# A change to a kernel

A Trainium2 kernel in raw Bass. Each change is traced through the code before it is run; then its result is given, and at the end why.

## The inputs

From the reference program:

~~~python
D_MODEL = 1024
BATCH = 1
SEQ = 1024
DEPTH = 1
DEC_BATCH = 8
DEC_SEQ = 4
PAST_LEN = 4096
PAGE_SIZE = 128
N_MEM = 256
EPS = 1e-6
A_HEADS = 8
A_KV_HEADS = 2
A_GROUP = A_HEADS // A_KV_HEADS
A_HD = 64
WINDOW = 128
A_BLOCK = 128
N_BUCKETS = 32
MAX_DISTANCE = 128
B_HEADS = 4
B_DK = 64
B_DV = 128
B_RANK = 16
B_TAU = 16.0
B_CHUNK = 64
C_HEADS = 4
C_HD = 128
P_HEADS = 8
P_NKEYS = 128
P_DKEY = 256
P_TOPK = 16
P_EXPERTS = P_NKEYS * P_NKEYS
P_BLOCK = 256
A_W = A_HEADS * A_HD
A_KVW = A_KV_HEADS * A_HD
B_KW = B_HEADS * B_DK
B_VW = B_HEADS * B_DV
C_W = C_HEADS * C_HD
N_BRANCH = 3
IN_SIZES = (A_W, A_KVW, A_KVW, B_KW, B_KW, B_VW, B_RANK, B_VW, C_W, N_BRANCH * D_MODEL)
IN_OFFSETS = [int(o) for o in np.cumsum(IN_SIZES)[:-1]]
IN_WIDTH = int(sum(IN_SIZES))
kernel_name = 'hybrid_swa_gla_mem_peer_step'
~~~

The reference program's inputs, by name, type and shape:

~~~text
x_prompt: float32 [1, 1024, 1024]
x_sample: float32 [8, 4, 1024]
mem_prompt: float32 [1, 256, 1024]
cache_win_k: float32 [1, 8, 128, 2, 64]
cache_win_v: float32 [1, 8, 128, 2, 64]
state_gla: float32 [1, 8, 4, 64, 128]
cache_mem_k: float32 [1, 8, 256, 4, 128]
cache_mem_v: float32 [1, 8, 256, 4, 128]
norm1_g: float32 [1, 1024]
w_in: float32 [1, 1024, 5904]
b_gates: float32 [1, 3072]
a_qnorm_g: float32 [1, 64]
a_knorm_g: float32 [1, 64]
a_sinks: float32 [1, 8]
rel_bias: float32 [32, 8]
b_gate_w2: float32 [1, 16, 256]
b_gate_b: float32 [1, 256]
b_gn_g: float32 [1, 128]
c_qnorm_g: float32 [1, 128]
c_knorm_g: float32 [1, 128]
mem_norm_g: float32 [1, 1024]
w_mem_kv: float32 [1, 1024, 1024]
w_br_a: float32 [1, 512, 1024]
w_br_b: float32 [1, 512, 1024]
w_br_c: float32 [1, 512, 1024]
w_out: float32 [1, 1024, 1024]
norm2_g: float32 [1, 1024]
peer_wq: float32 [1, 1024, 2048]
peer_k1: float32 [1, 128, 128]
peer_k2: float32 [1, 128, 128]
peer_u: float32 [1, 16384, 1024]
peer_v: float32 [1, 16384, 1024]
~~~

## The kernel

This version passes the check below. Parts that the changes do not touch are left out, as marked.

~~~python
from contextlib import ExitStack
# ... lines 2 to 7 stand in the diff
AX = mybir.AxisListType.X
P = 128
D = 1024
KT = D // P
TP, NB, TS = 1024, 8, 4
T = TP + NB * TS
NMEM = 256
TM = T + NMEM
CH = T // 3
CHUNKS = [(c * CH, (c + 1) * CH) for c in range(3)]
# ... lines 18 to 20 left out
QA, KA, QB, KB, RB, QC, NF = 0, 4, 5, 7, 9, 13, 17
WIN = 128
WK = WIN + TS
EXT = 384
# ... lines 25 to 31 stand in the diff
        self.eng, self.sem, self.n = eng, sem, count
    def __call__(self, ins):
        ins.then_inc(self.sem, 1)
        self.n += 1
        self.eng.wait_ge(self.sem, self.n)
class Mem:
# ... lines 38 to 43 stand in the diff
        @block.sync
        def _(sp):
            n = 0
            def load(dst, src):
                nonlocal n
                sp.dma_start(dst, src).then_inc(loaded, 16)
# ... lines 50 to 52 left out
            load(m.norm2[:], d["norm2_g"])
            load(m.memg[:], d["mem_norm_g"])
            for half in range(2):
                load(m.qg[64 * half:64 * half + 64, :], d["a_qnorm_g"])
                load(m.kg[64 * half:64 * half + 64, :], d["a_knorm_g"])
# ... lines 58 to 63 left out
            for kv in range(2):
                src = bass.AP(tensor=d["a_sinks"].tensor, offset=4 * kv, ap=[[1, 4], [0, 32], [1, 1]])
# ... lines 66 to 68 left out
            sp.wait_ge(loaded, n)
        @block.vector
        def _(dve):
            dve.memset(m.ones[:], 1.0)
            dve.memset(m.eps[:], EPS)
            dve.memset(m.one[:], 1.0)
def bias_by_distance(nc, m, d, sem):
    with ExitStack() as ctx:
        ext = ctx.enter_context(nc.sbuf_tensor("ext", [8, EXT], F32))
        cleared, picked, ready, out, back = (sem(f"bias_{x}") for x in ("cleared", "picked", "ready", "out", "back"))
        with nc.Block() as block:
            @block.tensor
            def _(pe):
                pe.matmul(m.ps[0:8, 0, 0:WIN], m.relb[:], m.const[0:32, C_HOT:C_HOT + WIN],
                          start=True, stop=True).then_inc(picked, 1)
            @block.vector
            def _(dve):
                dve.memset(ext[:], NEG).then_inc(cleared, 1)
                dve.wait_ge(cleared, 1)
                dve.wait_ge(picked, 1)
                dve.tensor_copy(ext[:, P:P + WIN], m.ps[0:8, 0, 0:WIN]).then_inc(ready, 1)
            @block.sync
            def _(sp):
                sp.wait_ge(ready, 1)
                sp.dma_start(d["skew"], ext[:].unsqueeze(1).broadcast_to([8, P, EXT])).then_inc(out, 16)
                sp.wait_ge(out, 16)
                for h in range(8):
                    src = bass.AP(tensor=d["skew"].tensor, offset=h * P * EXT + P - 1, ap=[[EXT - 1, P], [1, 2 * P]])
                    sp.dma_start(m.bias[:, h // 4, h % 4, :], src).then_inc(back, 16)
                    src = bass.AP(tensor=d["skew"].tensor, offset=h * P * EXT + P - 1,
                                  ap=[[0, NB], [EXT - 1, TS], [1, WK]])
                    g = h % 4
                    sp.dma_start(m.bias_s[32 * g:32 * g + 32, h // 4, :], src).then_inc(back, 16)
                sp.wait_ge(back, 16 * 16)
def norm_features(nc, m, sem, tag, src, dst, parts, loads):
    width = src.shape[2]
    spans = [(a, min(a + CH, width)) for a in range(0, width, CH)]
# ... lines 106 to 124 stand in the diff
                act.wait_ge(summed, KT)
                for b, (a, z) in enumerate(spans):
                    act.activation(root[:, a:z], m.ps[:, b, 0:z - a], ACT.Sqrt, bias=m.eps[:, 0:1],
                                   scale=1.0 / D).then_inc(rooted, 1)
            @block.tensor
            def _(pe):
                for k in range(KT):
                    pe.wait_ge(squared, k + 1)
                    for b, (a, z) in enumerate(spans):
                        mm = pe.matmul(m.ps[:, b, 0:z - a], m.ones[:], sq[:, k % 2, a:z],
                                       start=(k == 0), stop=(k == KT - 1))
                    mm.then_inc(summed, 1)
            @block.vector
            def _(dve):
                dve.wait_ge(rooted, len(spans))
                dve.reciprocal(root[:], root[:]).then_inc(inv, 1)
                dve.wait_ge(inv, 1)
                for k in range(KT):
# ... lines 143 to 148 stand in the diff
        wv = ctx.enter_context(nc.sbuf_tensor("wmv", [P, KT, 512], F32))
        k_loaded, v_loaded, done, kept = (sem(f"mkv_{x}") for x in ("k_loaded", "v_loaded", "done", "kept"))
        with nc.Block() as block:
            @block.sync
            def _(sp):
                sp.dma_start(wk[:], d["w_mk"]).then_inc(k_loaded, 16)
                sp.dma_start(wv[:], d["w_mv"]).then_inc(v_loaded, 16)
            @block.tensor
            def _(pe):
                pe.wait_ge(k_loaded, 16)
                for h in range(4):
                    for k in range(KT):
                        mm = pe.matmul(m.ps[:, h, 0:NMEM], wk[:, h, k, :], m.xn[:, k, T:TM], start=(k == 0),
                                       stop=(k == KT - 1))
                    mm.then_inc(done, 1)
                pe.wait_ge(v_loaded, 16)
# ... lines 165 to 170 left out
            def _(act):
# ... lines 172 to 174 left out
                for c in range(2):
                    act.wait_ge(done, 5 + c)
                    act.copy(m.mv[:, c, :], m.ps[:, 4 + c, :]).then_inc(kept, 1)
                act.wait_ge(kept, 2)
                act.dma_start(d["out_mv"].rearrange("(c n) e -> n c e", c=2), m.mv[:]).then_inc(m.stored, 16)
def project(nc, m, d, sem):
    with ExitStack() as ctx:
# ... lines 182 to 184 left out
        w_loaded = [sem("w_loaded0"), sem("w_loaded1")]
# ... lines 186 to 242 left out
def norm_heads(nc, m, d, sem):
    blk, ones = m.const[:, C_BLK:C_BLK + P], m.ones[:]
# ... lines 245 to 251 left out
        def _(sp):
            sp.dma_start(d["out_wk"], m.f[:, KA, TP - WIN:TP]).then_inc(m.stored, 16)
            sp.dma_start(d["out_mk"], m.mk[:]).then_inc(m.stored, 16)
def norm_units(nc, m, sem, tag, units):
    with ExitStack() as ctx:
        sq = ctx.enter_context(nc.sbuf_tensor(f"{tag}_sq", [P, 4, CH], F32))
        rt = ctx.enter_context(nc.sbuf_tensor(f"{tag}_rt", [P, 4, CH], F32))
        squared, summed, rooted, inverted, scaled = (
            sem(f"{tag}_{x}") for x in ("squared", "summed", "rooted", "inverted", "scaled"))
        with nc.Block() as block:
            @block.scalar
            def _(act):
                for u in range(len(units) + 2):
# ... lines 265 to 270 left out
                    if v >= 0:
# ... lines 272 to 275 left out
                        act.activation(rt[:, v % 4, 0:w], m.ps[:, v % 8, 0:w], ACT.Sqrt, bias=m.eps[:, 0:1],
                                       scale=1.0 / units[v][2]).then_inc(rooted, 1)
            @block.tensor
            def _(pe):
                for u, (x, ones, _, _) in enumerate(units):
                    w = x.shape[1]
                    pe.wait_ge(squared, u + 1)
                    if u >= 8:
                        pe.wait_ge(rooted, u - 7)
                    pe.matmul(m.ps[:, u % 8, 0:w], ones, sq[:, u % 4, 0:w], start=True, stop=True).then_inc(summed, 1)
            @block.vector
            def _(dve):
                for u, (x, _, _, gain) in enumerate(units):
                    w = x.shape[1]
                    dve.wait_ge(rooted, u + 1)
                    dve.reciprocal(rt[:, u % 4, 0:w], rt[:, u % 4, 0:w]).then_inc(inverted, 1)
                    dve.wait_ge(inverted, u + 1)
                    dve.scalar_tensor_tensor(x, x, gain[:, 0:1], rt[:, u % 4, 0:w], ALU.mult,
                                             ALU.mult).then_inc(scaled, 1)
def attend_prompt(nc, m, sem, windowed):
    tag = "win" if windowed else "mem"
    units = [(n, kv) for n in range(BLK) for kv in range(2)] if windowed else [(n, 0) for n in range(BLK)]
    scale = 64 ** -0.5 if windowed else P ** -0.5
    ident = m.const[:, C_ID:C_ID + P]
    with ExitStack() as ctx:
# ... lines 301 to 303 left out
        scored, based, chained, maxed, expd, normed, turned, pt_kept, summed, kept = (
            sem(f"{tag}_{x}") for x in
            ("scored", "based", "chained", "maxed", "expd", "normed", "turned", "pt_kept", "summed", "kept"))
        MAXI, NMAX, SUM, SINK, INV = range(5)
        def lo(n):
            return P if windowed and n == 0 else 0
        with nc.Block() as block:
# ... lines 311 to 354 left out
            def _(dve):
                chain = Chain(dve, chained)
                for u in range(len(units) + 1):
                    if u < len(units):
# ... lines 359 to 361 left out
                        raw = m.ps[:, 2 * (u % 2):2 * (u % 2) + 2, :].rearrange("p b (j k) -> p (b j) k", j=2)[:, :, a:256]
# ... lines 363 to 421 left out
    scale = P ** -0.5
# ... lines 423 to 429 left out
        v_loaded, scored, chained, maxed, expd, normed, turned, pt_kept, summed = (
            sem(f"sm_{x}") for x in
            ("v_loaded", "scored", "chained", "maxed", "expd", "normed", "turned", "pt_kept", "summed"))
# ... lines 433 to 486 left out
            def _(act):
                act.wait_ge(maxed, 1)
                act.activation(s[:], s[:], ACT.Exp, bias=st[:, 1:2], scale=scale, accum_out=st[:, 2:3]).then_inc(expd, 1)
                act.wait_ge(turned, 1)
                act.copy(pt, m.ps[:, 4:8, :].rearrange("p b (i r) -> p (b i) r", i=4)).then_inc(pt_kept, 1)
                act.wait_ge(summed, 2)
                act.copy(m.f[:, QC:QC + 4, TP:T], m.ps[:, 0, 0:P].rearrange("p (h r) -> p h r", h=4))
def attend_window_samples(nc, m, d, sem):
    scale = 64 ** -0.5
# ... lines 496 to 503 left out
        loaded, keys, chained, scored, maxed, expd, normed, turned, pt_kept, summed = (
            sem(f"sw_{x}") for x in
            ("loaded", "keys", "chained", "scored", "maxed", "expd", "normed", "turned", "pt_kept", "summed"))
        with nc.Block() as block:
            @block.sync
            def _(sp):
                sp.dma_start(kk[:, :, 0:WIN], d["win_k"]).then_inc(loaded, 16)
                sp.dma_start(cv[:], d["win_v"].rearrange("b s c -> s b c")).then_inc(loaded, 16)
                sp.wait_ge(loaded, 32)
                sp.wait_ge(keys, 2)
                sp.dma_start(d["out_wks"], kk[:, :, TS:WK]).then_inc(m.stored, 16)
                sp.wait_ge(m.stored, m.stores - 16)
# ... lines 516 to 588 left out
            def _(sp):
                sp.dma_start(scan[:], d["scan"].broadcast_to([P, T])).then_inc(scan_loaded, 16)
            @block.tensor
            def _(pe):
                for j in range(2):
                    for c, (a, e) in enumerate(CHUNKS):
                        pe.matmul(m.ps[:, 3 * j + c, 0:CH], m.w2[:, j * P:j * P + P], m.lr[:, a:e],
                                  start=True, stop=True).then_inc(zed, 1)
# ... lines 597 to 619 left out
        spans = [(0, TP // GC, GC, GC // 2 - 1), (TP, NB, TS, 1)]
# ... lines 621 to 679 left out
        def _(act):
            for t in range(NT):
                r = tile_rows(t)
                act.wait_ge(turned, t + 1)
                act.copy(g.kt[0:r, t, :], m.ps[0:r, t % 8, 0:256]).then_inc(kept, 1)
# ... lines 685 to 791 left out
            def _(sp):
                sp.wait_ge(advanced, 1 + 2 * BLK)
                sp.dma_start(d["out_sp"], state[:, (2 * BLK) % 3]).then_inc(m.stored, 16)
                sp.wait_ge(m.stored, m.stores)
def gla_samples(nc, m, g, d, sem):
    with ExitStack() as ctx:
# ... lines 798 to 800 left out
        loaded, scored, masked, inner, outer, copied, split, updated, advanced, out = (
# ... lines 802 to 876 left out
            def _(act):
                act.wait_ge(inner, 1)
                act.wait_ge(outer, 1)
                for e, dst in enumerate((g.aq, g.kl)):
                    ins = act.copy(dst[:, :, cols], m.ps[:, 2, e * 64:e * 64 + 64].rearrange("p (j t) -> p j t", j=2))
                ins.then_inc(copied, 1)
def finish_gla(nc, m, g, d, sem):
    units = [((g.aq, g.kl)[h % 2][:, h // 2, a:z], m.ones[:], P, m.gng) for h in range(4) for a, z in CHUNKS]
    norm_units(nc, m, sem, "glan", units)
    sig, gated = sem("silu_sigmoid"), sem("silu_gated")
# ... lines 887 to 890 left out
            def _(act):
                for h in range(4):
                    if h >= 2:
                        act.wait_ge(gated, h - 1)
                    act.activation(x[:, h % 2], m.f[:, RB + h, :], ACT.Sigmoid).then_inc(sig, 1)
            @block.vector
            def _(dve):
                for h in range(4):
                    dve.wait_ge(sig, h + 1)
                    r = m.f[:, RB + h, :]
                    chain_in = dve.tensor_tensor(r, r, x[:, h % 2], ALU.mult)
                    chain_in.then_inc(gated, 1)
                    dve.wait_ge(gated, h + 1)
                    dve.tensor_tensor(r, r, (g.aq, g.kl)[h % 2][:, h // 2, :], ALU.mult)
def merge(nc, m, d, sem):
    first = (QA, RB, QC)
    with ExitStack() as ctx:
        w = ctx.enter_context(nc.sbuf_tensor("wm_ring", [P, 2, 36, P], F32))
        sg = ctx.enter_context(nc.sbuf_tensor("merge_sg", [P, 4, CH], F32))
        loaded = [sem("wm_loaded0"), sem("wm_loaded1")]
        done, gated, added, multiplied = (sem(f"merge_{x}") for x in ("done", "gated", "added", "multiplied"))
        units = [(j, c, r) for j in range(KT) for c in range(3) for r in range(3)]
        with nc.Block() as block:
            @block.sync
            def _(sp):
                for j in range(KT):
                    if j >= 2:
                        sp.wait_ge(done, 9 * (j - 1))
                    sp.dma_start(w[:, j % 2], d["w_m"][j]).then_inc(loaded[j % 2], 16)
# ... lines 920 to 937 left out
            def _(act):
                for u, (j, c, r) in enumerate(units):
# ... lines 940 to 944 left out
                    act.activation(sg[:, u % 4], m.ps[:, 2 * (u % 4), 0:CH], ACT.Sigmoid,
                                   bias=m.gates_b[:, j, r:r + 1]).then_inc(gated, 1)
            @block.vector
            def _(dve):
                for u, (j, c, r) in enumerate(units):
# ... lines 950 to 953 left out
                    dve.tensor_tensor(x, sg[:, u % 4], m.ps[:, 2 * (u % 4) + 1, 0:CH], ALU.mult).then_inc(multiplied, 1)
                    dve.wait_ge(multiplied, u + 1)
                    if r:
                        dve.tensor_tensor(dst, dst, x, ALU.add).then_inc(added, 1)
                        dve.wait_ge(added, adds(u))
def project_out(nc, m, d, sem):
    with ExitStack() as ctx:
        w = ctx.enter_context(nc.sbuf_tensor("wo_ring", [P, 2, KT, P], F32))
        x_loaded = sem("wo_x_loaded")
        loaded = [sem("wo_loaded0"), sem("wo_loaded1")]
        done, added = sem("wo_done"), sem("wo_added")
        with nc.Block() as block:
            @block.sync
            def _(sp):
                for n in range(KT):
                    if n >= 2:
                        sp.wait_ge(done, 3 * (n - 1))
                    sp.dma_start(w[:, n % 2], d["w_out"][n]).then_inc(loaded[n % 2], 16)
                    if n == 0:
                        sp.dma_start(m.x2[:], d["x"][:, :, 0:T]).then_inc(x_loaded, 16)
            @block.tensor
            def _(pe):
                for n in range(KT):
                    pe.wait_ge(loaded[n % 2], 16 * (n // 2 + 1))
                    for c, (a, z) in enumerate(CHUNKS):
                        u = 3 * n + c
                        if u >= 8:
                            pe.wait_ge(added, u - 7)
                        for k in range(KT):
                            mm = pe.matmul(m.ps[:, u % 8, 0:CH], w[:, n % 2, k, :], m.h[:, k, a:z], start=(k == 0),
# ... lines 984 to 986 left out
            def _(dve):
                dve.wait_ge(x_loaded, 16)
                for n in range(KT):
                    for c, (a, z) in enumerate(CHUNKS):
                        u = 3 * n + c
                        dve.wait_ge(done, u + 1)
                        dve.tensor_tensor(m.x2[:, n, a:z], m.x2[:, n, a:z], m.ps[:, u % 8, 0:CH], ALU.add).then_inc(added, 1)
def choose_experts(nc, m, d, sem):
    NEGK = -3e38
# ... lines 996 to 1002 stand in the diff
        top = sb("ptop", [P, 2, NT, TOPK])
        idx = sb("pidx", [P, 2, NT, TOPK], U32)
        idf = sb("pidf", [P, 2, NT, TOPK])
        cand = sb("pcand", [P, NT, TOPK, TOPK])
        best = sb("pbest", [P, NT, TOPK])
        expo = sb("pexpo", [P, NT, TOPK])
        pos = sb("ppos", [P, NT, TOPK], U32)
# ... lines 1010 to 1017 stand in the diff
        with nc.Block() as block:
            def exp_gates(act, h):
                act.wait_ge(centred, h + 1)
                act.activation(expo[:], expo[:], ACT.Exp).then_inc(expd, 1)
            def gate_sums(h, dve, step, after):
                step(dve.tensor_reduce(tot[:], expo[:], AX, ALU.add))
                after(0)
                step(dve.reciprocal(tot[:], tot[:]))
                after(0)
                step(dve.tensor_tensor(m.gate[:, :, h * TOPK:h * TOPK + TOPK], expo[:],
                                       tot[:].unsqueeze(2).broadcast_to([P, NT, TOPK]), ALU.mult))
                after(0)
            @block.sync
# ... lines 1031 to 1049 stand in the diff
                    for g in range(3):
                        u = 3 * n + g
                        if u >= 2:
                            pe.wait_ge(sc_kept, u - 1)
                        for t in range(4 * g, min(4 * g + 4, NT)):
                            r = tile_rows(t)
                            mm = pe.matmul(m.ps[0:r, 6 + u % 2, (t % 4) * NK:(t % 4) * NK + NK],
                                           q[:, n % 2, t * P:t * P + r], keys[:, n % 2, :], start=True, stop=True)
                        mm.then_inc(scored, 1)
                queries(0)
                pe.wait_ge(keys_loaded, 16)
                for n in range(2 * HEADS):
# ... lines 1062 to 1069 stand in the diff
                    for g in range(3):
                        u = 3 * n + g
                        act.wait_ge(scored, u + 1)
                        r, k = (P, 4) if g < 2 else (T - TP, 1)
                        act.copy(sc[0:r, n % 2, 4 * g:4 * g + k, :],
                                 m.ps[0:r, 6 + u % 2, 0:k * NK].rearrange("p (t k) -> p t k", k=NK)).then_inc(sc_kept, 1)
                def keep_queries(n):
                    act.wait_ge(projected, n + 1)
                    if n >= 2:
                        act.wait_ge(scored, 3 * (n - 1))
# ... lines 1080 to 1087 stand in the diff
                    if n % 2 and n >= 3:
                        exp_gates(act, n // 2 - 1)
                exp_gates(act, HEADS - 1)
# ... lines 1091 to 1156 left out
def build_gate_matrix(nc, m, d, sem):
    with ExitStack() as ctx:
        def sb(name, shape, dt=F32):
            return ctx.enter_context(nc.sbuf_tensor(name, shape, dt))
# ... lines 1161 to 1166 left out
        stored = [sem("gm_stored0"), sem("gm_stored1")]
# ... lines 1168 to 1171 left out
            def _(pe):
                for s in range(3):
                    for t in range(NT):
                        r, u = tile_rows(t), s * NT + t
                        if u >= 8:
                            pe.wait_ge(t_kept, u - 7)
                        pe.transpose(m.ps[:, u % 8, 0:r], srcs[s][0:r, t, :],
                                     m.const[0:r, C_ID:C_ID + r]).then_inc(turned, 1)
            @block.scalar
            def _(act):
                for s in range(3):
                    for t in range(NT):
                        r, u = tile_rows(t), s * NT + t
                        act.wait_ge(turned, u + 1)
                        act.copy(turned_in[:, s, t * P:t * P + r], m.ps[:, u % 8, 0:r]).then_inc(t_kept, 1)
        GROUPS = TBG // 4
        with nc.Block() as block:
            @block.vector
            def _(dve):
                def group(g, first, q):
# ... lines 1192 to 1206 left out
            def _(pe):
                def group(g, first, q):
                    pe.wait_ge(made, g + 1)
                    if not first:
                        pe.wait_ge(copied, g - 1)
                    for i in range(4):
                        mm = pe.matmul(m.ps[:, q, i * P:i * P + P], hot[:, 4 * q + i, :], wgt[:, 4 * q + i, :],
                                       start=True, stop=True)
                    mm.then_inc(used, 1)
                group(0, True, 0)
                group(1, True, 1)
                with pe.Fori(1, T // 8) as i:
                    group(2 * i, False, 0)
                    group(2 * i + 1, False, 1)
            @block.scalar
            def _(act):
                for blk in range(T // TBG):
                    if blk >= 2:
                        act.wait_ge(stored[blk % 2], 16 * (blk // 2))
                    with act.Fori(0, GROUPS // 2) as i:
                        for q in range(2):
                            g = 2 * i + q
                            act.wait_ge(used, g + (blk * GROUPS + 1))
                            act.copy(out[:, blk % 2, :, bass.ds(4 * g, 4)].rearrange("p n t -> p t n"),
                                     m.ps[:, q, :].rearrange("p (t n) -> p t n", t=4)).then_inc(copied, 1)
            @block.sync
# ... lines 1233 to 1345 stand in the diff
        @block.sync
        def _(sp):
            sp.dma_start(d["out_y"], m.x2[:]).then_inc(out, 16)
            sp.wait_ge(out, 16)
            sp.wait_ge(m.stored, m.stores)
def build(nc, d, until=99):
    with ExitStack() as ctx:
        m = Mem()
        signals, handles = ExitStack(), []
        def sem(name):
            handles.append(signals.enter_context(nc.semaphore(name)))
            return handles[-1]
# ... lines 1358 to 1360 left out
                def _(sp):
                    for x in handles:
                        sp.sem_clear(x)
            signals.close()
            handles.clear()
        def sb(stack, name, shape, dt=F32):
            return stack.enter_context(nc.sbuf_tensor(name, shape, dt))
        m.ps = ctx.enter_context(nc.psum_tensor("ps", [P, 8, 512], F32))
        m.const, m.ones = sb(ctx, "const", [P, C_END]), sb(ctx, "ones", [P, P])
        m.norm2 = sb(ctx, "norm2", [P, KT])
        m.eps, m.one = sb(ctx, "eps", [P, 1]), sb(ctx, "one", [P, 1])
        m.xn = sb(ctx, "xn", [P, KT, TM])
        m.x2 = m.xn[:, :, 0:T]
        m.stored = ctx.enter_context(nc.semaphore("stored"))
        m.stores = 16 * (1 + 1 + NB + 1 + 2 + 1 + 1)
        with ExitStack() as mix:
# ... lines 1377 to 1384 left out
            norm_features(nc, m, sem, "n1", m.xn, m.xn, [(0, T, m.norm1), (T, TM, m.memg)], d["x"])
# ... lines 1386 to 1398 left out
                    m.bias = sb(window, "bias", [P, 2, 4, 256])
# ... lines 1400 to 1416 left out
            merge(nc, m, d, sem)
            project_out(nc, m, d, sem)
        clear_semaphores()
# ... lines 1420 to 1427 stand in the diff
                if until == 9:
                    return m
                build_gate_matrix(nc, m, d, sem)
# ... lines 1431 to 1456 left out
def lay_out(x):
# ... lines 1458 to 1477 left out
    gates = gl.reshape(KT, P, 3, KT, P).transpose(3, 1, 2, 0, 4).reshape(KT, P, 24, P)
# ... lines 1479 to 1482 left out
    a["w_q"] = c(tiles(x["peer_wq"][0]))
# ... lines 1484 to 1500 left out
    a["const"], a["scan"] = constants()
    return a
OUTS = {
# ... lines 1504 to 1510 stand in the diff
    t.update({name: nc.dram_tensor(name, shape, F32).ap() for name, shape in SCRATCH.items()})
    return t
def kernel(**inputs):
# ... lines 1514 to 1520 left out
    y = np.asarray(r["out_y"]).transpose(2, 1, 0).reshape(T, D)
# ... lines 1522 to 1534 left out
~~~

## The check

Each version is built for the chip and then run in the instruction-level simulator with its race detector on. The run must end, and the outputs must be finite and agree with the reference within bounds. A version can fail by a data race, a semaphore race, a deadlock, NaN or inf, wrong values, a read of memory that it has not written, or a refusal by the build. The simulator fills memory that was never written with NaN and refuses most reads of bytes that still belong to an earlier tile. The race detector takes semaphore waits and drains, with what follows from them, as order. Queue order serves between TensorE's matmuls and transposes, except in the row-tile case below; on another engine it does not order a compute instruction's write after an earlier compute instruction's read, whatever the distance. It also counts as data races, when nothing orders them, two engines on one PSUM bank and 32-partition quadrant, reads included; two matmuls from different row tiles of one tiling mode into one bank and quadrant; and two Pool instructions in which different Q7 cores both read or both write the same 16 partitions, the cores being counted from each operand's start partition. A wait on an engine's compute instruction covers its earlier compute instructions. Most reads of SBUF or PSUM bytes last written under another tensor's name are refused, padding included.

## Change 1, to the kernel above

~~~diff
--- before.py
+++ after.py
@@ -2,6 +2,7 @@
 import concourse.bass as bass
 from concourse import mybir
 F32 = mybir.dt.float32
+F32R = mybir.dt.float32r
 U32 = mybir.dt.uint32
 ALU = mybir.AluOpType
 ACT = mybir.ActivationFunctionType
@@ -25,7 +26,7 @@
 GC = 64
 HEADS, TOPK, NK = 8, 16, 128
 NT = BLK + 1
-TBG = 88
+TBG = 48
 C_ID, C_BLK, C_IOTA, C_TRI, C_TRIS, C_OWN, C_SEL, C_HOT, C_END = 0, 128, 256, 384, 448, 480, 488, 496, 624
 class Chain:
     def __init__(self, eng, sem, count=0):
@@ -38,6 +39,10 @@
     pass
 def tile_rows(t):
     return P if t < BLK else T - TP
+def exact_product(pe, out, w, x, first, last):
+    pe.matmul(out, w[0], x[0], start=first, stop=False)
+    pe.matmul(out, w[0], x[1], start=False, stop=False)
+    return pe.matmul(out, w[1], x[0], start=False, stop=last)
 def load_small(nc, m, d, sem):
     loaded = sem("small_loaded")
     with nc.Block() as block:
@@ -106,19 +111,17 @@
     with ExitStack() as ctx:
         sq = ctx.enter_context(nc.sbuf_tensor(f"{tag}_sq", [P, 2, width], F32))
         root = ctx.enter_context(nc.sbuf_tensor(f"{tag}_root", [P, width], F32))
-        x_loaded = [sem(f"{tag}_loaded{k}") for k in range(KT)] if loads else None
+        x_loaded = [sem(f"{tag}_loaded{k}") for k in range(KT)]
         squared, summed, rooted, inv = (sem(f"{tag}_{x}") for x in ("squared", "summed", "rooted", "inverted"))
         with nc.Block() as block:
             @block.sync
             def _(sp):
-                if loads:
-                    for k in range(KT):
-                        sp.dma_start(src[:, k, :], loads[:, k, :]).then_inc(x_loaded[k], 16)
+                for k in range(KT):
+                    sp.dma_start(src[:, k, :], loads[:, k, :]).then_inc(x_loaded[k], 16)
             @block.scalar
             def _(act):
                 for k in range(KT):
-                    if loads:
-                        act.wait_ge(x_loaded[k], 16)
+                    act.wait_ge(x_loaded[k], 16)
                     if k >= 2:
                         act.wait_ge(summed, k - 1)
                     act.activation(sq[:, k % 2, :], src[:, k, :], ACT.Square).then_inc(squared, 1)
@@ -143,6 +146,52 @@
                     for a, z, gain in parts:
                         dve.scalar_tensor_tensor(dst[:, k, a:z], src[:, k, a:z], gain[:, k:k + 1], root[:, a:z],
                                                  ALU.mult, ALU.mult)
+def norm_and_split(nc, m, sem):
+    spans = [(a, min(a + CH, T)) for a in range(0, T, CH)]
+    with ExitStack() as ctx:
+        sq = ctx.enter_context(nc.sbuf_tensor("n2_sq", [P, 2, T], F32))
+        full = ctx.enter_context(nc.sbuf_tensor("n2_full", [P, 2, T], F32))
+        root = ctx.enter_context(nc.sbuf_tensor("n2_root", [P, T], F32))
+        squared, summed, rooted, inv, scaled, high, low = (
+            sem(f"n2_{x}") for x in ("squared", "summed", "rooted", "inverted", "scaled", "high", "low"))
+        with nc.Block() as block:
+            @block.scalar
+            def _(act):
+                for k in range(KT):
+                    if k >= 2:
+                        act.wait_ge(summed, k - 1)
+                    act.activation(sq[:, k % 2, :], m.x2[:, k, :], ACT.Square).then_inc(squared, 1)
+                act.wait_ge(summed, KT)
+                for b, (a, z) in enumerate(spans):
+                    act.activation(root[:, a:z], m.ps[:, b, 0:z - a], ACT.Sqrt, bias=m.eps[:, 0:1],
+                                   scale=1.0 / D).then_inc(rooted, 1)
+                for k in range(KT):
+                    act.wait_ge(scaled, k + 1)
+                    act.copy(m.hn[0][:, k, :], full[:, k % 2, :]).then_inc(high, 1)
+            @block.tensor
+            def _(pe):
+                for k in range(KT):
+                    pe.wait_ge(squared, k + 1)
+                    for b, (a, z) in enumerate(spans):
+                        mm = pe.matmul(m.ps[:, b, 0:z - a], m.ones[:], sq[:, k % 2, a:z],
+                                       start=(k == 0), stop=(k == KT - 1))
+                    mm.then_inc(summed, 1)
+            @block.vector
+            def _(dve):
+                for b, (a, z) in enumerate(spans):
+                    dve.wait_ge(rooted, b + 1)
+                    dve.reciprocal(root[:, a:z], root[:, a:z]).then_inc(inv, 1)
+                dve.wait_ge(inv, len(spans))
+                for k in range(KT + 1):
+                    if k < KT:
+                        if k >= 2:
+                            dve.wait_ge(low, k - 1)
+                        dve.scalar_tensor_tensor(full[:, k % 2, :], m.x2[:, k, :], m.norm2[:, k:k + 1], root[:],
+                                                 ALU.mult, ALU.mult).then_inc(scaled, 1)
+                    if k:
+                        dve.wait_ge(high, k)
+                        dve.tensor_tensor(m.hn[1][:, k - 1, :], full[:, (k - 1) % 2, :],
+                                          m.hn[0][:, k - 1, :].bitcast(F32), ALU.subtract).then_inc(low, 1)
 def project_memory(nc, m, d, sem):
     with ExitStack() as ctx:
         wk = ctx.enter_context(nc.sbuf_tensor("wmk", [P, 4, KT, P], F32))
@@ -996,7 +1045,8 @@
     with ExitStack() as ctx:
         def sb(name, shape, dt=F32):
             return ctx.enter_context(nc.sbuf_tensor(name, shape, dt))
-        w = sb("wq_ring", [P, 2, KT, P])
+        raw = sb("wq_raw", [P, KT, P])
+        w = (sb("wq_high", [P, 2, KT, P], F32R), sb("wq_low", [P, 2, KT, P], F32R))
         keys = sb("keys", [P, 2, NK])
         q = sb("pq", [P, 2, T])
         sc = sb("psc", [P, 2, NT, NK])
@@ -1010,8 +1060,7 @@
         half = sb("phalf", [P, 2, NT, TOPK], U32)
         halff = sb("phalff", [P, 2, NT, TOPK])
         tot = sb("ptot", [P, NT])
-        w_loaded = [sem("wq_loaded0"), sem("wq_loaded1")]
-        keys_loaded = sem("pk_loaded")
+        w_loaded, w_high, w_low, keys_loaded = (sem(f"wq_{x}") for x in ("loaded", "high", "low", "keys_loaded"))
         projected, q_kept, scored, sc_kept, sc_used, seq, centred, expd = (
             sem(f"peer_{x}") for x in
             ("projected", "q_kept", "scored", "sc_kept", "sc_used", "seq", "centred", "expd"))
@@ -1031,19 +1080,19 @@
             def _(sp):
                 sp.dma_start(keys[:], d["keys"]).then_inc(keys_loaded, 16)
                 for n in range(2 * HEADS):
-                    if n >= 2:
-                        sp.wait_ge(projected, n - 1)
-                    sp.dma_start(w[:, n % 2], d["w_q"][n]).then_inc(w_loaded[n % 2], 16)
+                    if n:
+                        sp.wait_ge(w_low, n)
+                    sp.dma_start(raw[:], d["w_q"][n]).then_inc(w_loaded, 16)
             @block.tensor
             def _(pe):
                 def queries(n):
-                    pe.wait_ge(w_loaded[n % 2], 16 * (n // 2 + 1))
+                    pe.wait_ge(w_low, n + 1)
                     if n >= 2:
                         pe.wait_ge(q_kept, n - 1)
                     for c, (a, z) in enumerate(CHUNKS):
                         for k in range(KT):
-                            mm = pe.matmul(m.ps[:, 3 * (n % 2) + c, 0:CH], w[:, n % 2, k, :], m.hn[:, k, a:z],
-                                           start=(k == 0), stop=(k == KT - 1))
+                            mm = exact_product(pe, m.ps[:, 3 * (n % 2) + c, 0:CH], [x[:, n % 2, k, :] for x in w],
+                                               [x[:, k, a:z] for x in m.hn], k == 0, k == KT - 1)
                     mm.then_inc(projected, 1)
                 def scores(n):
                     pe.wait_ge(q_kept, n + 1)
@@ -1062,8 +1111,19 @@
                     if n + 1 < 2 * HEADS:
                         queries(n + 1)
                     scores(n)
+            @block.gpsimd
+            def _(pool):
+                for n in range(2 * HEADS):
+                    pool.wait_ge(w_high, n + 1)
+                    pool.tensor_tensor(w[1][:, n % 2], raw[:], w[0][:, n % 2].bitcast(F32), ALU.subtract).then_inc(w_low, 1)
             @block.scalar
             def _(act):
+                def round_weights(n):
+                    if n < 2 * HEADS:
+                        act.wait_ge(w_loaded, 16 * (n + 1))
+                        if n >= 2:
+                            act.wait_ge(projected, n - 1)
+                        act.copy(w[0][:, n % 2], raw[:]).then_inc(w_high, 1)
                 def keep_scores(n):
                     if n >= 2:
                         act.wait_ge(sc_used, n - 1)
@@ -1080,8 +1140,11 @@
                     ins = act.copy(q[:, n % 2, :].rearrange("p (c t) -> p c t", c=3),
                                    m.ps[:, 3 * (n % 2):3 * (n % 2) + 3, 0:CH])
                     ins.then_inc(q_kept, 1)
+                round_weights(0)
+                round_weights(1)
                 keep_queries(0)
                 for n in range(2 * HEADS):
+                    round_weights(n + 2)
                     if n + 1 < 2 * HEADS:
                         keep_queries(n + 1)
                     keep_scores(n)
@@ -1233,113 +1296,177 @@
             def _(sp):
                 for blk in range(T // TBG):
                     sp.wait_ge(copied, GROUPS * (blk + 1))
-                    sp.dma_start(d["gates"][:, :, blk * TBG:blk * TBG + TBG].rearrange("n p t -> p n t"),
-                                 out[:, blk % 2]).then_inc(stored[blk % 2], 16)
+                    sp.dma_start(d["gates"][blk], out[:, blk % 2]).then_inc(stored[blk % 2], 16)
                 for i in range(2):
                     sp.wait_ge(stored[i], 16 * (T // TBG // 2))
 def run_experts(nc, m, d, sem):
     GR = 2
+    LAST = NK // GR - 1
     with ExitStack() as ctx:
         def sb(name, shape, dt=F32):
             return ctx.enter_context(nc.sbuf_tensor(name, shape, dt))
-        ut = sb("x_u", [P, 2, KT, P])
-        vt = sb("x_v", [P, 2, GR, D])
-        gt = sb("x_g", [P, 2, T])
-        hid = sb("x_h", [P, 2, GR, T])
-        u_loaded, v_loaded, g_loaded = ([sem(f"x_{w}_loaded{i}") for i in range(2)] for w in "uvg")
-        hidden, gelu_done, gated, multiplied, added = (
-            sem(f"x_{x}") for x in ("hidden", "gelu", "gated", "multiplied", "added"))
+        u_raw = sb("x_u", [P, KT, P])
+        u = (sb("x_u_high", [P, GR, KT, P], F32R), sb("x_u_low", [P, GR, KT, P], F32R))
+        v_raw = [m.xn[:, 4 * i:4 * i + 4, T:TM] for i in range(GR)]
+        v = (sb("x_v_high", [P, GR, D], F32R), sb("x_v_low", [P, GR, D], F32R))
+        gates = sb("x_g", [P, T // TBG, GR, TBG])
+        act = sb("x_act", [P, GR, T])
+        split = (sb("x_act_high", [P, 2, GR, T], F32R), sb("x_act_low", [P, 2, GR, T], F32R))
+        u_loaded, g_loaded = sem("x_u_loaded"), sem("x_g_loaded")
+        v_loaded = [sem(f"x_v_loaded{i}") for i in range(GR)]
+        hidden, gelu_done, gated, act_high, act_low, u_high, u_low, v_high, v_low, multiplied, added = (
+            sem(f"x_{x}") for x in ("hidden", "gelu", "gated", "act_high", "act_low", "u_high", "u_low", "v_high",
+                                    "v_low", "multiplied", "added"))
+        def all_groups(eng, group):
+            group(0, 0, True, False, False)
+            group(1, 1, False, True, False)
+            with eng.Fori(1, LAST // 2) as i:
+                group(2 * i, 0, False, False, False)
+                group(2 * i + 1, 1, False, False, False)
+            group(LAST - 1, 0, False, False, False)
+            group(LAST, 1, False, False, True)
         with nc.Block() as block:
             @block.sync
             def _(sp):
-                def group(g, p, first, second):
+                def group(g, p, first, second, last):
                     for i in range(GR):
                         n = g * GR + i
+                        if not (first and i == 0):
+                            sp.wait_ge(u_low, n)
+                        sp.dma_start(u_raw[:], d["u"][bass.ds(n, 1)].rearrange("o p k n -> p (o k) n")).then_inc(u_loaded, 16)
+                        if i == 0:
+                            if not first:
+                                sp.wait_ge(gated, GR * g)
+                            src = bass.AP(tensor=d["gates"].tensor, offset=g * (GR * TBG),
+                                          ap=[[NK * TBG, P], [NK * NK * TBG, T // TBG], [1, GR * TBG]])
+                            sp.dma_start(gates[:].rearrange("p b i t -> p b (i t)"), src).then_inc(g_loaded, 16)
                         if not first:
-                            sp.wait_ge(hidden, 3 * (n - 1))
-                        sp.dma_start(ut[:, i], d["u"][bass.ds(n, 1)].rearrange("o p k n -> p (o k) n")).then_inc(u_loaded[i], 16)
-                        if not first:
-                            sp.wait_ge(gated, n - 1)
-                        sp.dma_start(gt[:, i], d["gates"][bass.ds(n, 1)].rearrange("o p t -> p (o t)")).then_inc(g_loaded[i], 16)
-                    if not (first or second):
-                        sp.wait_ge(multiplied, 24 * (g - 1))
-                    sp.dma_start(vt[:, p], d["v"][bass.ds(g * GR, GR)].rearrange("i p e -> p i e")).then_inc(v_loaded[p], 16)
-                group(0, 0, True, False)
-                group(1, 1, False, True)
-                with sp.Fori(1, NK // GR // 2) as i:
-                    group(2 * i, 0, False, False)
-                    group(2 * i + 1, 1, False, False)
-            @block.tensor
-            def _(pe):
-                def hidden_products(g, p, first):
+                            sp.wait_ge(v_low, n - 1)
+                        sp.dma_start(v_raw[i], d["v"][bass.ds(n, 1)].rearrange("o p (k e) -> p (o k) e", k=4)).then_inc(v_loaded[i], 16)
+                all_groups(sp, group)
+            @block.tensor
+            def _(pe):
+                def hidden_products(g, first):
                     for i in range(GR):
                         n = g * GR + i
-                        pe.wait_ge(u_loaded[i], 16 * (g + 1))
+                        pe.wait_ge(u_low, n + 1)
                         if not first:
                             pe.wait_ge(gelu_done, 3 * (n - 1))
                         for c, (a, z) in enumerate(CHUNKS):
                             for k in range(KT):
-                                mm = pe.matmul(m.ps[:, 3 * i + c, 0:CH], ut[:, i, k, :], m.hn[:, k, a:z],
-                                               start=(k == 0), stop=(k == KT - 1))
+                                mm = exact_product(pe, m.ps[:, 3 * i + c, 0:CH], [x[:, i, k, :] for x in u],
+                                                   [x[:, k, a:z] for x in m.hn], k == 0, k == KT - 1)
                             mm.then_inc(hidden, 1)
-                def output_products(g, p, half, first):
-                    pe.wait_ge(v_loaded[p], 16 * (half + 1))
-                    pe.wait_ge(gated, GR * g + GR)
-                    for u in range(24):
-                        j, c = u // 3, u % 3
+                def output_products(g, p, first):
+                    pe.wait_ge(v_low, GR * g + GR)
+                    pe.wait_ge(act_low, GR * g + GR)
+                    for x in range(24):
+                        j, c = x // 3, x % 3
                         a, z = CHUNKS[c]
-                        if not (first and u < 2):
-                            pe.wait_ge(added, 24 * g + u - 1)
+                        if not (first and x < 2):
+                            pe.wait_ge(added, 24 * g + x - 1)
                         for i in range(GR):
-                            mm = pe.matmul(m.ps[:, 6 + u % 2, 0:CH], vt[:, p, i, j * P:j * P + P], hid[:, p, i, a:z],
-                                           start=(i == 0), stop=(i == GR - 1))
+                            mm = exact_product(pe, m.ps[:, 6 + x % 2, 0:CH], [y[:, i, j * P:j * P + P] for y in v],
+                                               [y[:, p, i, a:z] for y in split], i == 0, i == GR - 1)
                         mm.then_inc(multiplied, 1)
-                hidden_products(0, 0, True)
-                hidden_products(1, 1, False)
-                output_products(0, 0, 0, True)
+                hidden_products(0, True)
+                hidden_products(1, False)
+                output_products(0, 0, True)
                 with pe.Fori(1, NK // GR // 2) as i:
-                    hidden_products(2 * i, 0, False)
-                    output_products(2 * i - 1, 1, i - 1, False)
-                    hidden_products(2 * i + 1, 1, False)
-                    output_products(2 * i, 0, i, False)
-                last = NK // GR - 1
-                output_products(last, 1, last // 2, False)
-            @block.scalar
-            def _(act):
-                def group(g, p, early):
-                    for i in range(GR):
-                        n = g * GR + i
-                        if not early:
-                            act.wait_ge(multiplied, 24 * (g - 1))
-                        for c, (a, z) in enumerate(CHUNKS):
-                            act.wait_ge(hidden, 3 * n + c + 1)
-                            act.activation(hid[:, p, i, a:z], m.ps[:, 3 * i + c, 0:CH], ACT.Gelu).then_inc(gelu_done, 1)
-                group(0, 0, True)
-                group(1, 1, True)
-                with act.Fori(1, NK // GR // 2) as i:
-                    group(2 * i, 0, False)
-                    group(2 * i + 1, 1, False)
+                    hidden_products(2 * i, False)
+                    output_products(2 * i - 1, 1, False)
+                    hidden_products(2 * i + 1, False)
+                    output_products(2 * i, 0, False)
+                output_products(LAST, 1, False)
+            @block.scalar
+            def _(sc):
+                def round_u(n, i, first=False):
+                    sc.wait_ge(u_loaded, 16 * (n + 1))
+                    if not first:
+                        sc.wait_ge(hidden, 3 * (n - 1))
+                    sc.copy(u[0][:, i], u_raw[:]).then_inc(u_high, 1)
+                def round_act(g, p, i, early):
+                    sc.wait_ge(gated, GR * g + i + 1)
+                    if not early:
+                        sc.wait_ge(multiplied, 24 * (g - 1))
+                    sc.copy(split[0][:, p, i], act[:, i]).then_inc(act_high, 1)
+                def round_v(g, i, first):
+                    sc.wait_ge(v_loaded[i], 16 * (g + 1))
+                    if not first:
+                        sc.wait_ge(multiplied, 24 * g)
+                    sc.copy(v[0][:, i].rearrange("p (k e) -> p k e", k=4), v_raw[i]).then_inc(v_high, 1)
+                def gelu(n, i, first):
+                    if not first:
+                        sc.wait_ge(act_low, n - 1)
+                    for c, (a, z) in enumerate(CHUNKS):
+                        sc.wait_ge(hidden, 3 * n + c + 1)
+                        sc.activation(act[:, i, a:z], m.ps[:, 3 * i + c, 0:CH], ACT.Gelu).then_inc(gelu_done, 1)
+                def group(g, p, first, second, last):
+                    n = GR * g
+                    round_u(n + 1, 1, first)
+                    if not first:
+                        round_act(g - 1, 1 - p, 1, second)
+                        round_v(g - 1, 0, second)
+                    gelu(n, 0, first)
+                    if not last:
+                        round_u(n + 2, 0)
+                    round_act(g, p, 0, first or second)
+                    if not first:
+                        round_v(g - 1, 1, second)
+                    gelu(n + 1, 1, first)
+                round_u(0, 0, True)
+                all_groups(sc, group)
+                round_act(LAST, LAST % 2, 1, False)
+                for i in range(GR):
+                    round_v(LAST, i, False)
             @block.gpsimd
             def _(pool):
-                def group(g, p):
+                def group(g):
+                    pool.wait_ge(g_loaded, 16 * (g + 1))
                     for i in range(GR):
-                        n = g * GR + i
-                        pool.wait_ge(g_loaded[i], 16 * (g + 1))
-                        pool.wait_ge(gelu_done, 3 * n + 3)
-                        pool.tensor_tensor(hid[:, p, i, :], hid[:, p, i, :], gt[:, i, :], ALU.mult).then_inc(gated, 1)
-                with pool.Fori(0, NK // GR // 2) as i:
-                    group(2 * i, 0)
-                    group(2 * i + 1, 1)
+                        pool.wait_ge(gelu_done, 3 * (g * GR + i) + 3)
+                        x = act[:, i].rearrange("p (b t) -> p b t", t=TBG)
+                        pool.tensor_tensor(x, x, gates[:, :, i], ALU.mult).then_inc(gated, 1)
+                with pool.Fori(0, NK // GR) as g:
+                    group(g)
             @block.vector
             def _(dve):
-                def group(g):
-                    for u in range(24):
-                        j, c = u // 3, u % 3
+                def rest_u(n, i):
+                    dve.wait_ge(u_high, n + 1)
+                    dve.tensor_tensor(u[1][:, i], u_raw[:], u[0][:, i].bitcast(F32), ALU.subtract).then_inc(u_low, 1)
+                def rest_act(g, p, i):
+                    dve.wait_ge(act_high, GR * g + i + 1)
+                    dve.tensor_tensor(split[1][:, p, i], act[:, i], split[0][:, p, i].bitcast(F32),
+                                      ALU.subtract).then_inc(act_low, 1)
+                def rest_v(g, i):
+                    dve.wait_ge(v_high, GR * g + i + 1)
+                    dve.tensor_tensor(v[1][:, i].rearrange("p (k e) -> p k e", k=4), v_raw[i],
+                                      v[0][:, i].bitcast(F32).rearrange("p (k e) -> p k e", k=4),
+                                      ALU.subtract).then_inc(v_low, 1)
+                def add_outputs(g):
+                    for x in range(24):
+                        j, c = x // 3, x % 3
                         a, z = CHUNKS[c]
-                        dve.wait_ge(multiplied, 24 * g + u + 1)
-                        dve.tensor_tensor(m.x2[:, j, a:z], m.x2[:, j, a:z], m.ps[:, 6 + u % 2, 0:CH], ALU.add).then_inc(added, 1)
-                with dve.Fori(0, NK // GR) as g:
-                    group(g)
+                        dve.wait_ge(multiplied, 24 * g + x + 1)
+                        dve.tensor_tensor(m.x2[:, j, a:z], m.x2[:, j, a:z], m.ps[:, 6 + x % 2, 0:CH], ALU.add).then_inc(added, 1)
+                def group(g, p, first, second, last):
+                    n = GR * g
+                    rest_u(n + 1, 1)
+                    if not first:
+                        rest_act(g - 1, 1 - p, 1)
+                        rest_v(g - 1, 0)
+                    if not last:
+                        rest_u(n + 2, 0)
+                    rest_act(g, p, 0)
+                    if not first:
+                        rest_v(g - 1, 1)
+                        add_outputs(g - 1)
+                rest_u(0, 0)
+                all_groups(dve, group)
+                rest_act(LAST, LAST % 2, 1)
+                for i in range(GR):
+                    rest_v(LAST, i)
+                add_outputs(LAST)
 def store_output(nc, m, d, sem):
     out = sem("y_stored")
     with nc.Block() as block:
@@ -1420,8 +1547,8 @@
         if until == 7:
             return m
         with ExitStack() as peer:
-            m.hn = sb(peer, "hn", [P, KT, T])
-            norm_features(nc, m, sem, "n2", m.x2, m.hn, [(0, T, m.norm2)], None)
+            m.hn = (sb(peer, "hn_high", [P, KT, T], F32R), sb(peer, "hn_low", [P, KT, T], F32R))
+            norm_and_split(nc, m, sem)
             with ExitStack() as chosen:
                 m.e1, m.e2, m.gate = (sb(chosen, x, [P, NT, HEADS * TOPK]) for x in ("e1", "e2", "gate"))
                 choose_experts(nc, m, d, sem)
@@ -1504,7 +1631,7 @@
     "out_y": (P, KT, T), "out_wk": (P, WIN), "out_wv": (WIN, P), "out_sp": (P, 2, P), "out_mk": (P, 4, NMEM),
     "out_mv": (NMEM, 512), "out_wks": (P, NB, WIN), "out_wvs": (NB, WIN, P), "out_ss": (NB, 4, 64, P),
 }
-SCRATCH = {"skew": (8, P, EXT), "gates": (NK, NK, T)}
+SCRATCH = {"skew": (8, P, EXT), "gates": (T // TBG, NK, NK, TBG)}
 def declare(nc, arrays):
     t = {name: nc.dram_tensor(f"in_{name}", x.shape, F32, kind="ExternalInput").ap() for name, x in arrays.items()}
     t.update({name: nc.dram_tensor(name, shape, F32, kind="ExternalOutput").ap() for name, shape in OUTS.items()})
~~~

### Trace

1. Hunks in order.
- `F32R` is added, and `TBG` goes from 88 to 48.
- `exact_product` issues three F32R matmuls (high·high, high·low, low·high) into one PSUM output.
- `norm_features` loses its `if loads` branches. `norm_and_split` is new: `n2_sq`, `n2_full`, `n2_root`, PSUM banks 0-2, seven semaphores.
- `choose_experts`: single `raw` buffer, pair `w`, semaphores `w_loaded`, `w_high`, `w_low`, and new Pool and ScalarE work.
- Gate store: `d["gates"][blk]`, with scratch shape (22, 128, 128, 48).
- `run_experts`: rewritten on SP, PE, ScalarE, Pool and VectorE, with `v_raw` inside `m.xn`.
- `m.hn` becomes a pair of F32R tensors.

2. Sizes with `TBG = 48`. T = 1024 + 32 = 1056, so T // TBG = 22 blocks and GROUPS = 12. 22·12 = 264 groups; PE makes 2 + 2·131 = 264. Stores alternate over two semaphores, 11 each, and the final wait `16 * (T // TBG // 2)` = 176 = 16·11. The counts agree.

3. Does the gates read match the store? The store puts (blk, p, n, t) at blk·128·128·48 + p·128·48 + n·48 + t. The load uses offset g·96 and steps 128·48 over p, 128·128·48 over b, and 1 over 96, which is (i, t) with n = 2g + i. It lands in `gates` as p, b, (i t), and Pool reads `gates[:, :, i]` as [128, 22, 48] against `act` viewed as (b t). Layout is consistent.

4. `norm_and_split`, k = 0, 1, 2, 7. ScalarE rewrites `sq[:, k % 2]` after `act.wait_ge(summed, k - 1)`, which covers the matmuls of k-2. Sqrt reads banks 0-2 after `summed` = 8, when PE is finished. VectorE waits for `inv` = 3 before reading `root`. For `full[:, 0]` at k = 2, is the ScalarE copy of k = 0 finished? VectorE passed `dve.wait_ge(high, 1)` in trip 1 and `low` ≥ 1 in trip 2, so both readers are done. The last trip, k = 8, waits for `high` ≥ 8, which ScalarE supplies without needing anything later. This block closes.

5. `choose_experts` weights. SP loads raw(n) after `w_low` ≥ n. ScalarE rounds after `w_loaded` ≥ 16(n+1), and for n ≥ 2 after `projected` ≥ n-1, so PE has finished with slot n % 2. Pool follows on `w_high`, and PE follows on `w_low` ≥ n+1. Is there a cycle? round(0) and round(1) need only loads and Pool. round(2) needs `projected` ≥ 1, and PE's queries(0) needs only `w_low` ≥ 1. PE then does queries(1) and scores(0); the u = 2 wait on `sc_kept` is met by `keep_scores(0)`, behind `keep_queries(1)`, which needs `projected` ≥ 2, already produced. At n = 14 and 15 `round_weights` returns empty. It terminates.

6. Space in `run_experts`, in bytes per partition: `xn` 41984, the pair `hn` 67584, `const` 2496, `ones` 512, small ones about 40; new: `u_raw` 4096, `u` 16384, `v` 16384, `gates` 8448, `act` 8448, `split` 33792. The sum is about 200168 of about 208 KiB usable, as the Trainium skill's SBUF page gives. Whether the `chosen` tensors are freed before the call stands in omitted lines. `v_raw` is columns 1056 to 1311 of `xn`, disjoint from `x2`, and still the same tensor name.

7. `all_groups`: LAST = 63, groups 0 and 1, `Fori(1, 31)` giving 2 to 61, then 62 and 63. Every group occurs once. PE's order hidden(0), hidden(1), output(0), … , output(63) also covers all.

8. SP's program for the first trips, from its `group`:
- g = 0: u(0), gates(0), v(0), then `u_low` ≥ 1, u(1), v(1).
- g = 1, i = 0 (n = 2): `u_low` ≥ 2, u(2), `gated` ≥ 2, gates(1), then `sp.wait_ge(v_low, n - 1)`, i.e. `v_low` ≥ 1, then v(2).
- g = 1, i = 1 (n = 3): `u_low` ≥ 3, u(3), `v_low` ≥ 2, v(3).

So the load u(3) stands behind the wait `v_low` ≥ 1 on the same queue. The wait itself protects `v_raw[0]`, which holds v(0).

9. Who raises `v_low` to 1? Only `rest_v`, on VectorE. VectorE's program: `rest_u(0, 0)`; group(0): `rest_u(1, 1)`, `rest_u(2, 0)`, `rest_act(0, 0, 0)`, with `rest_v` skipped because `first` is True. group(1): `rest_u(3, 1)` first, then `rest_act(0, 0, 1)`, then `rest_v(0, 0)`. So `v_low` = 1 comes after `rest_u(3, 1)`, whose opening is `dve.wait_ge(u_high, 4)`.

10. Who raises `u_high` to 4? ScalarE's `round_u`: `round_u(0)`, then in group(0) `round_u(1)` and `round_u(2)`, giving 3. The fourth is `round_u(n + 1, 1, first)` with n = 2, the first line of group(1). It opens with `sc.wait_ge(u_loaded, 64)`. `u_loaded` gets 16 from each u load; with u(0), u(1), u(2) issued it stands at 48.

11. Could ScalarE or VectorE have reached the v work another way? `round_v(0, 0)` also sits after `round_u(3)` in ScalarE's group(1), so `v_high` ≥ 1 is blocked too. The queue that executes waits is taken in program order, so no engine can step over its wait. The cycle is: SP holds u(3) until `v_low` ≥ 1; `v_low` needs VectorE past `u_high` ≥ 4; `u_high` 4 needs ScalarE past `u_loaded` ≥ 64; that needs u(3).

12. Is everything before the cycle reachable, so that the stall is actually met? `gated` ≥ 2 needs gelu(0) and gelu(1), which need `hidden` 6 from u(0) and u(1); `u_low` 3 needs `round_u(2)`, whose `hidden` ≥ 3 is supplied. ScalarE's `round_act(0, 0, 0)` needs `gated` ≥ 1 only. PE stops in hidden(1) at n = 3, waiting for `u_low` ≥ 4, so it also joins the stall. Nothing earlier blocks, and no branch avoids it, since `first` is False at g = 1.

13. Remaining places. `output_products` accumulates six matmuls per bank with `start` only on the first; PSUM banks 0-5 and 6-7 are separated. `act` is rewritten after `act_low` ≥ n-1, and `split` after `multiplied` ≥ 24(g-1). `u[1]` is protected through `round_u`'s wait on `hidden`. Pool's operands are all SBUF. No race appears in these lines.

14. Weighing: the wait cycle in the second expert group does not depend on timing, and it is the only fault found. The earlier blocks appear sound. The forecast is that the kernel stops in `run_experts` with SP waiting for `v_low` ≥ 1, ScalarE for `u_loaded` ≥ 64 and VectorE for `u_high` ≥ 4: a deadlock.

Verdict before the run: it deadlocks (chance of passing: 4 in 100).

### Result

The version deadlocked.

~~~text
DeadlockException: Deadlock detected!
simulate(): machine quiescent with 18 timeline(s) still parked — deadlock:
  core 0 I-11429: parked on SemWait { wait: SyncWait { sync_type: semaphore, id: 217, ant_name: Some("x_v_low"), wait_mode: sem_ge_imm, wait_value: Some(1), wait_reg: None }, receive_overhead_ns: 0 }
  core 0 I-11744: parked on SemWait { wait: SyncWait { sync_type: semaphore, id: 219, ant_name: Some("x_u_low"), wait_mode: sem_ge_imm, wait_value: Some(4), wait_reg: None }, receive_overhead_ns: 12 }
  core 0 I-12952: parked on SemWait { wait: SyncWait { sync_type: semaphore, id: 252, ant_name: Some("x_u_loaded"), wait_mode: sem_ge_imm, wait_value: Some(64), wait_reg: None }, receive_overhead_ns: 4 }
  core 0 I-13221: parked on SemWait { wait: SyncWait { sync_type: semaphore, id: 224, ant_name: Some("x_gelu"), wait_mode: sem_ge_reg, wait_value: None, wait_reg: Some("Pool_tmp_13218") }, receive_overhead_ns: 35 }
  core 0 I-13243: parked on SemWait { wait: SyncWait { sync_type: semaphore, id: 220, ant_name: Some("x_u_high"), wait_mode: sem_ge_imm, wait_value: Some(4), wait_reg: None }, receive_overhead_ns: 7 }
[cut]
~~~

## Trying a fix

Step 11 found it. The message's `x_v_low` 1, `x_u_low` 4, `x_u_loaded` 64 and `x_u_high` 4 are the parked waits of SP, PE, ScalarE and VectorE; the printout is cut. SP must issue u(n+1) before waiting to refill v(n), as its consumers do.

~~~diff
--- before.py
+++ after.py
@@ -1332,7 +1332,7 @@
                     for i in range(GR):
                         n = g * GR + i
-                        if not (first and i == 0):
-                            sp.wait_ge(u_low, n)
-                        sp.dma_start(u_raw[:], d["u"][bass.ds(n, 1)].rearrange("o p k n -> p (o k) n")).then_inc(u_loaded, 16)
+                        if not (last and i == GR - 1):
+                            sp.wait_ge(u_low, n + 1)
+                            sp.dma_start(u_raw[:], d["u"][bass.ds(n + 1, 1)].rearrange("o p k n -> p (o k) n")).then_inc(u_loaded, 16)
                         if i == 0:
                             if not first:
@@ -1344,4 +1344,5 @@
                             sp.wait_ge(v_low, n - 1)
                         sp.dma_start(v_raw[i], d["v"][bass.ds(n, 1)].rearrange("o p (k e) -> p (o k) e", k=4)).then_inc(v_loaded[i], 16)
+                sp.dma_start(u_raw[:], d["u"][bass.ds(0, 1)].rearrange("o p k n -> p (o k) n")).then_inc(u_loaded, 16)
                 all_groups(sp, group)
             @block.tensor
~~~

SP now issues u(3) before the wait for `v_low` ≥ 1, so `rest_u(3, 1)` and then `rest_v(0, 0)` can finish. One load before the groups plus 127 inside them makes 128, and `u_raw` is still refilled only after `u_low` ≥ n + 1. gates(g) now follows u(2g+1), which needs only `rest_u(2g, 0)`. The last group stops at u(127). The main risk is a race or a wrong value that the deadlock hid. Chance of passing: 85 in 100.

The patched version passed the check.

The run shows that the loop ends and that the check finds no race or wrong value behind the deadlock; the version was not run on a chip. The patch cures the fault. It also queues gates(g) behind u(2g+1), an order that the cure does not need. "SP must issue u(n+1)" is too strong: v loads on another queue could also break the cycle. "needs only" overlooks, from g = 2 on, the `v_low` wait queued before u(2g+1).

## Why change 1 failed

The rule is that an engine takes its waits in program order, so a load may not stand behind a wait that can be met only after its consumers have taken that load. It comes from the code, where no other queue issues u loads. Before the change the v load waited for `multiplied` of group g-2, which PE reaches with u loads already issued. A chip would hang as well (not run); the Trainium skill's hang page lists an unsatisfiable set of semaphore waits as a cause.

The trace in hindsight. The verdict of a deadlock was right, and steps 8 to 11 decided it; they hold. Step 12 also placed PE's stall correctly. Step 6 left open whether the `chosen` tensors are freed, since those lines are omitted; the simulator ran as far as the expert loop, so the build accepted the space. Step 13 named no second fault, and the patched version's pass fits that.

To carry over. When one queue loads several ring buffers in turn and the consumers on other engines take them in a different order, run the first trips of every queue, until each buffer has been refilled, and check that no load the consumers need first stands behind a wait that only their later work can meet.
